# A change to a kernel

A Trainium2 kernel in raw Bass. Each change is traced through the code before it is run; then its result is given, and at the end why.

## The inputs

From the reference program:

~~~python
D_MODEL = 1024
BATCH = 1
SEQ = 512
DEPTH = 2
HEAD_DIM = 64
ROPE_DIMS = HEAD_DIM // 4
ROPE_THETA = 500000.0
Q_BLOCK = 128
CONV_W = 3
CONV_WIDTH = 512
DIFF_HEADS = 4
DIFF_V_DIM = 2 * HEAD_DIM
NSA_HEADS = 8
NSA_GROUPS = 2
NSA_HPG = NSA_HEADS // NSA_GROUPS
CMP_BLOCK = 32
CMP_STRIDE = 16
SEL_BLOCK = 64
SEL_TOPK = 16
N_LOCAL_SEL = 2
WINDOW = 512
PHI_HIDDEN = 128
BRANCH_WIDTH = 512
N_BRANCHES = 3
D_FF = 2816
ALPHA = (2 * DEPTH) ** 0.25
BETA = (8 * DEPTH) ** -0.25
LN_EPS = 1e-5
NEG = -1e30
BIG = 1e30
COL_SIZES = (CONV_WIDTH, CONV_WIDTH, CONV_WIDTH,
             DIFF_HEADS * 2 * HEAD_DIM, DIFF_HEADS * 2 * HEAD_DIM, DIFF_HEADS * DIFF_V_DIM,
             NSA_HEADS * HEAD_DIM, 6 * NSA_GROUPS * HEAD_DIM, N_BRANCHES * NSA_HEADS,
             N_BRANCHES * D_MODEL)
D_IN = sum(COL_SIZES)
SPLIT_POINTS = tuple(int(c) for c in np.cumsum(COL_SIZES)[:-1])
N_MIXERS = 2
N_A_LAYERS = (DEPTH + 1) // 2
N_B_LAYERS = DEPTH // 2
RMS_EPS = 1e-6
def setup_inputs(seed=0):
    out = dict(first_inputs(seed))
    for name, value in second_inputs(seed + 1).items():
        if name != "x":
            out[name + "_2"] = value
    return out
def setup_inputs(seed=0):
    import zlib
    import numpy as np
    out = dict(_drawn_inputs(seed))
    spreads = {}
    factors = {'diff_lambda': 2.957,
     'diff_subln': 6.569,
     'ffn_conv_b': 3.234,
     'a_gate_b_2': 8.0,
     'b_w1_2': 8.0,
     'b_w2_2': 8.0,
     'b_a0_2': 3.055,
     'b_a1_2': 3.023,
     'b_a2_2': 3.154,
     'b_gn_b_2': 8.0,
     'nsa_cmp_pos': 4.416,
     'a_conv_b_2': 3.256,
     'a_b_out_2': 3.48}
    for name, (base, spread) in spreads.items():
        noise = np.random.default_rng([zlib.crc32(name.encode()), seed]).standard_normal(out[name].shape)
        drawn = base * np.exp(spread * noise) if base else spread * noise
        out[name] = __import__('jax').numpy.asarray(drawn.astype(out[name].dtype))
    for name, factor in factors.items():
        out[name] = (out[name] * factor).astype(out[name].dtype)
    return out
~~~

## The kernel

This version passes the check below. Parts that the changes do not touch are left out, as marked.

~~~python
import concourse.bass as bass
from concourse import mybir
from concourse.alu_op_type import AluOpType as ALU
from contextlib import ExitStack
import math
import numpy as np
F32 = mybir.dt.float32
F32R = mybir.dt.float32r
ACT = mybir.ActivationFunctionType
AXX = mybir.AxisListType.X
P = 128
S = 512
D = 1024
KT = D // P
ST = S // P
DEPTH = 2
HD = 64
DH = 4
NH = 8
NG = 2
HPG = NH // NG
CMP_BLOCK, CMP_STRIDE = 32, 16
NCMP = (S - CMP_BLOCK) // CMP_STRIDE + 1
DFF = 2816
FT = DFF // P
ALPHA = (2 * DEPTH) ** 0.25
LN_EPS = 1e-5
NEG = -1e30
SCALE = HD ** -0.5
RING = 4
CHUNK = 8 * P
C_Z, C_DV, C_VSG, C_PHI, C_MERGE, C_WO, C_UP, C_DOWN = 28, 4, 4, 4, 36, 8, 2 * FT, 24
B_Z = 0
B_VSG = B_Z + C_Z
B_PHI = B_VSG + C_VSG
B_DV = B_PHI + C_PHI
B_MERGE = B_DV + C_DV
B_WO = B_MERGE + C_MERGE
B_UP = B_WO + C_WO
# ... lines 40 to 45 stand in the diff
def rot_bank(r):
    return 4 + r % 4 if r < R_NQ else 6 + r % 2
VSG_N = 2 * P + 3 * NH
PCOL = {}
_at = 0
for _name, _n in (("conv_a", 12), ("subln", 1), ("ln1_g", 8), ("ln1_b", 8), ("ln2_g", 8), ("ln2_b", 8),
                  ("up_w", 2 * FT * 3), ("up_b", 2 * FT), ("pos", 2 * CMP_BLOCK), ("phi_w2k", P), ("phi_w2v", HD),
                  ("lam", 4 * HD), ("lam_init", 1), ("lam_keep", 1)):
    PCOL[_name] = (_at, _n)
    _at += _n
NPAR = _at
CCOL = {}
_at = 0
for _name, _n in (("ident", P), ("rot", P), ("maskneg", P), ("mean", P), ("cmask", ST * NCMP),
                  ("cvalid", ST * NCMP), ("cos", S), ("sin", S), ("eps", 1)):
    CCOL[_name] = (_at, _n)
    _at += _n
NCST = _at
S2 = 256
MH, MT = 4, 2
MEM_TURNED = (6, 4, 4, 4)
F2T = 4 * KT
RMS_EPS, GN_EPS = 1e-6, 64e-5
LRU_C = 8.0
K0 = math.exp(-0.5)
RC = S // P
QU = 4
RU = RC * KT * 2 // QU
SUB = 32
C_LRU_IN, C_LRU_GATE, C_LRU_OUT = 16, 4, 8
C_RKV, C_LORA, C_RWO = 24, 4, 8
C_MQ, C_MK, C_MV, C_MO = 8, 8, 8, 8
HALF = F2T // 2
C_HUP, C_HDN = HALF, 2 * KT
B_MFF = C_MQ + C_MK + C_MV + C_MO
C_TAIL = B_MFF + 2 * (C_HUP + C_HDN)
B_LRU = DEPTH * CPL
B_TAIL0 = B_LRU + C_LRU_IN + C_LRU_GATE + C_LRU_OUT
B_RWKV = B_TAIL0 + C_TAIL
B_LORA = B_RWKV + KT
B_V = B_LORA + C_LORA
B_R = B_V + KT
B_RWO = B_R + KT
B_TAIL1 = B_RWO + C_RWO
N_CHUNKS = B_TAIL1 + C_TAIL
SPLIT_RUNS = ((B_LRU, C_LRU_IN), (B_LRU + C_LRU_IN + C_LRU_GATE, C_LRU_OUT + C_TAIL),
              (B_TAIL1 - C_RWO, C_RWO + C_TAIL))
SPL = CPL - C_PHI
def n_split(c):
    if c < CPL:
        return c if c <= B_PHI else c - C_PHI
    return DEPTH * SPL + sum(min(max(c - b, 0), n) for b, n in SPLIT_RUNS)
HI0 = KT
SRC = {n: KT * i for i, n in enumerate(("lru_in", "lru_out", "q0", "o0", "up0", "rwo", "q1", "o1", "up1"))}
NHR = D // HD
P2COL = {}
_at = 0
for _name, _n in (("ln", 2 * 6 * KT), ("mem_norm", KT), ("conv_w", 4 * KT), ("conv_b", KT), ("b_in", 2 * KT),
                  ("gate_b", 2 * KT), ("lam", KT), ("b_out", KT), ("mu", 6 * KT), ("w0", KT), ("a0", KT), ("k_k", KT),
                  ("k_a", KT), ("r_k", KT), ("gn_g", KT), ("gn_b", KT), ("rms_eps", 1), ("gn_eps", 1)):
    P2COL[_name] = (_at, _n)
    _at += _n
NPAR2 = _at
C2COL = {}
# ... lines 110 to 114 left out
UNITS = [("diff", qi, hp) for qi in range(ST) for hp in range(DH // 2)] + \
        [(b, qi, w) for b in (0, 1) for qi in range(ST) for w in range(HPG // 2)]
# ... lines 117 to 126 left out
def build(nc, a, out, stop=None):
    ctx = ExitStack()
    with ctx:
# ... lines 130 to 133 left out
        ps = ctx.enter_context(nc.psum_tensor("ps", [P, 8, 512], F32))
# ... lines 135 to 158 left out
        NB = NG * NCMP
# ... lines 160 to 180 left out
        VSG = sb("VSG", [P, ST, VSG_N])
# ... lines 182 to 187 left out
        H = sb("PHI", [P, 2, NG, NCMP])
        KCC = sb("KCC", [P, 32])
        VCC = sb("VCC", [32, NG, HD])
        CS = sb("CS", [P, ST, NH, NCMP])
# ... lines 192 to 210 left out
        tokc = sem("tokc")
# ... lines 212 to 216 left out
        cs_step = sem("cs_step")
# ... lines 218 to 255 left out
        YC_ADD = LE[:].rearrange("p a b c t -> p (a b c t)")[:, 0:HPG * HD]
# ... lines 257 to 265 left out
        CSF = CS[:].rearrange("p t h n -> p (t h n)")
# ... lines 267 to 366 left out
        def _(pe):
# ... lines 368 to 416 left out
            def tokens(split, j, part, n):
                pe.wait_ge(w_lo, split + 1)
                for t in range(ST):
                    for e in range(2):
                        k, c = 2 * part + e, slice(t * P, t * P + P)
                        ins = three(ps[:, t, 0:n], XH[:, k, c], XL[:, k, c], RH[:, j, e * 512:e * 512 + n],
                                    RL[:, j, e * 512:e * 512 + n], k == 0, k == KT - 1)
                ins.then_inc(used, 1)
            def shift(l, i):
                pe.wait_ge(ln["dve"], (l * 2 + i) * 3 + LN_FIRST)
                mm(ps[:, 4, :], cst("mean"), X[:, 0, :], start=True, stop=True).then_inc(ln["sums"], 1)
            def sums(l, i):
                at = l * 2 + i
                pe.wait_ge(ln["dve"], at * LN_DVE + LN_SUM)
                mm(ps[:, 4, :], cst("mean"), RS[:], start=True, stop=False)
                pe.wait_ge(ln["qadd"], at * (KT - 3) + KT - 3)
                mm(ps[:, 5, :], cst("mean"), QSUM, start=True, stop=False)
            def sums_of(l, i, n):
                at, last = l * 2 + i, n == KT - 1
                pe.wait_ge(ln["xc"], at * KT + n + 1)
                ins = mm(ps[:, 4, :], cst("mean"), X[:, n, :], start=False, stop=last)
                if last:
                    ins.then_inc(ln["sums"], 1)
                pe.wait_ge(ln["act"], at * LN_ACT + n + 1)
                ins = mm(ps[:, 5, :], cst("mean"), SQ[n % 2], start=False, stop=last)
                if last:
                    ins.then_inc(ln["sums"], 1)
            def scores(l, u):
                kind, qi, which = UNITS[u]
                W = (qi + 1) * P
                if u > 0:
                    pe.wait_ge(at_exp, l * NU + u)
                for m in ((0, 1, 2, 3) if kind == "diff" else (0, 2, 1, 3)):
                    if kind == "diff":
                        h, o = 2 * which + m // 2, (m % 2) * HD
                        q, k = Z[o:o + HD, Z_DQ + h, qi * P:W], Z[o:o + HD, Z_DK + h, 0:W]
                    else:
                        o, r = (m // 2) * HD, 2 * which + m % 2
                        q, k = Z[o:o + HD, Z_NQ + r, qi * P:W], Z[o:o + HD, Z_KS + kind, 0:W]
                    mm(ps[:, m, 0:W], q, k, start=True, stop=False)
                for m in range(4):
                    ins = mm(ps[:, m, qi * P:W], CONST_R[:, 0:P], CONST_R[:, P:2 * P], start=False, stop=True)
                ins.then_inc(at_sc, 1)
            def turn(l, u, i):
                kind, qi, which = UNITS[u]
                t = HEADS_BEFORE[u] + i
                if i == 0:
                    if kind == "diff":
                        pe.wait_ge(at_comb, l * (NU // 3) + u + 1)
                    else:
                        pe.wait_ge(at_exp, l * NU + u + 1)
                if i >= 2:
                    pe.wait_ge(at_pta, l * 2 * NU + 2 * u + i - 1)
                elif U_CS <= u < U_SEL:
                    pe.wait_ge(cs_pt, l * ST + u - U_CS + 1)
                elif u > U_SEL:
                    pe.wait_ge(at_ptd, l * 2 * (NU - U_SEL) + 2 * (u - 1 - U_SEL) + i + 1)
                elif u > 0:
                    pe.wait_ge(at_pta, l * 2 * NU + 2 * (u - 1) + i + 1)
                m = 2 * i if kind == "diff" else i
                for kb in range(qi + 1):
                    ins = nc.tensor.transpose(ps[:, 4 + t % 2, kb * P:kb * P + P],
                                              PROB[:, (u % 2) * 4 + m, kb * P:kb * P + P], cst("ident"))
                ins.then_inc(at_tr, 1)
            def values(l, u, i):
                kind, qi, which = UNITS[u]
# ... lines 483 to 489 stand in the diff
                        pe.wait_ge(at_out, l * NU + u)
                if i < 2:
                    pe.wait_ge(at_pta, l * 2 * NU + 2 * u + i + 1)
                else:
                    pe.wait_ge(at_ptd, l * 2 * (NU - U_SEL) + 2 * (u - U_SEL) + i - 1)
                for kb in range(qi + 1):
                    if kind == "diff":
                        h = 2 * which + i
                        o, v = ps[:, 6, i * P:i * P + P], DV[:, kb, h * P:h * P + P]
                    else:
                        c = kind * P + (i // 2) * HD
                        o, v = ps[:, 6, i * HD:i * HD + HD], VSG[:, kb, c:c + HD]
                    ins = mm(o, PT[:, t % 4, kb * P:kb * P + P], v, start=(kb == 0), stop=(kb == qi))
                ins.then_inc(at_av, 1)
            for l in range(DEPTH):
                Q = l * (CPL // RING)
                W0 = l * SPL
                first_quad(W0, 0, XH, XL, x_ready, l * 16, 2, (zc, l * C_Z), 2 if l == 0 else RING - 1)
                with pe.Fori(1, Z_DQ // RING) as i:
                    for j in range(RING):
                        pe.wait_ge(zc, l * C_Z + i * RING + (j + 1))
                        product(W0 + i * RING + j, j, j, XH, XL)
                def rotate(r0, r1):
                    for r in range(r0, r1):
                        if r > R_NQ:
                            pe.wait_ge(rope, l * NR + r - 1)
                        elif r >= 4:
                            pe.wait_ge(rope, l * NR + r - 3)
                        mm(ps[:, rot_bank(r), :], cst("rot"), Z[:, ROPE_TILES[r], :], start=True, stop=True).then_inc(rot, 1)
                pe.wait_ge(cst_in, 16)
                pe.wait_ge(const_r, 1)
                for q in range(Z_DQ // RING, C_Z // RING):
                    for j in range(RING):
                        pe.wait_ge(zc, l * C_Z + q * RING + (j + 1))
                        product(W0 + q * RING + j, j, j, XH, XL)
                    if Z_DQ // RING < q < C_Z // RING - 1:
# ... lines 526 to 535 stand in the diff
                    kv, j = c // 2, (B_PHI + c) % RING
                    arrived(Q + (B_PHI + c) // RING, j)
                    for e in range(8):
                        ins = mm(ps[0:NB, 4 + kv, 0:P], BLK[:, kv, c % 2, e, :], w(j, e),
                                 start=(c % 2 == 0 and e == 0), stop=(c % 2 == 1 and e == 7))
                    ins.then_inc(used, 1)
                rotate(R_NQ + 2, NR)
                pe.wait_ge(tokc, l * 8 + 4)
                for j in range(2):
                    tokens(W0 + n_split(B_DV + j), j, j, DH * P)
                pe.wait_ge(rope, l * NR + NR)
                pe.wait_ge(cmp_step, l * 6 + 2)
                for kv in range(2):
                    ins = nc.tensor.transpose(ps[:, 6, kv * NB:kv * NB + NB], HB[:, kv, :], cst("ident")[0:NB, 0:NB])
                ins.then_inc(cmp_step, 1)
                tokens(W0 + n_split(B_DV + 2), 2, 2, DH * P)
                pe.wait_ge(cmp_step, l * 6 + 4)
                for g in range(NG):
                    mm(ps[:, 4, g * 32:g * 32 + NCMP], par("phi_w2k"), H[:, 0, g, :], start=True, stop=True)
                    ins = mm(ps[0:NCMP, 5, g * HD:g * HD + HD], H[:, 1, g, :], par("phi_w2v"), start=True, stop=True)
                ins.then_inc(cmp_step, 1)
                tokens(W0 + n_split(B_DV + 3), 3, 3, DH * P)
                pe.wait_ge(cmp_step, l * 6 + 6)
                for qi in range(ST):
                    for g in range(NG):
                        for r in range(HPG):
# ... lines 562 to 572 stand in the diff
                    ins.then_inc(cs_tr, 1)
                def values_cs(u, qi):
                    pe.wait_ge(cs_pt, l * ST + qi + 1)
                    pe.wait_ge(at_out, l * NU + u)
                    for h in range(NH):
                        e = SCR[0:NCMP, qi % 2 * 2 + h // 4, (h % 4) * P:(h % 4) * P + P]
                        ins = mm(ps[:, 6, h * HD:h * HD + HD], e, VCC[0:NCMP, h // HPG, :], start=True, stop=True)
                    ins.then_inc(cs_av, 1)
                for u in range(NU):
                    if u + 1 < NU:
                        scores(l, u + 1)
# ... lines 584 to 590 stand in the diff
                    if U_CS <= u < U_SEL:
                        values_cs(u, u - U_CS)
                    n = HEADS_OF[u]
                    turn(l, u, 0)
                    for i in range(n):
                        if i + 1 < n:
                            turn(l, u, i + 1)
                        values(l, u, i)
                pe.wait_ge(yb_step, l * 4 + 4)
                for c in range(4):
                    for t in range(ST):
                        ins = nc.tensor.transpose(ps[:, c, t * P:t * P + P], YB[:, t, c, :], cst("ident"))
                    ins.then_inc(ytr, 1)
                pe.wait_ge(at_out, l * NU + NU)
                pe.wait_ge(sg, l * NGATE + NGATE)
                for c in range(4):
                    for t in range(ST):
                        ins = nc.tensor.transpose(ps[:, 4 + c, t * P:t * P + P],
                                                  YC[:, t, 2 * c:2 * c + 2, :].rearrange("p h d -> p (h d)"), cst("ident"))
                    ins.then_inc(ytr, 1)
                def branch(b, p, c):
                    pe.wait_ge(w_lo, W0 + (n_split(B_BR) + c + 1))
                    for e in range(2):
                        n = 2 * p + e
                        pe.wait_ge(mg, l * 24 + b * 8 + n + 1)
                        for k in range(4):
                            ins = three(ps[:, n % 4, :], wh(c % RING, e * 4 + k), wl(c % RING, e * 4 + k),
                                        YH[b * 4 + k], YLs[b * 4 + k], k == 0, k == 3)
                    ins.then_inc(used, 1)
                pe.wait_ge(y_lo, l * Y_N + 8)
                for b in range(3):
                    if b == 2:
                        pe.wait_ge(y_lo, l * Y_N + 12)
                    for p in range(4):
                        branch(b, p, 4 * b + p)
                first_quad(W0 + n_split(B_WO), 0, MR, ML, y_lo, l * Y_N + 12, 1, (mg, l * 24 + 24), skewed=True)
                shift(l, 0)
                for j in range(RING):
                    pe.wait_ge(x1pre, l * RING + RING + (j + 1))
                    product(W0 + (n_split(B_WO) + RING + j), j, j, MR, ML)
                sums(l, 0)
                sums_of(l, 0, KT - 2)
                sums_of(l, 0, KT - 1)
                first_quad(W0 + n_split(B_UP), 0, XH, XL, x1, l * KT, 1, (up_c, l * C_UP))
                with pe.Fori(1, C_UP // RING) as i:
                    for j in range(RING):
                        pe.wait_ge(up_c, l * C_UP + i * RING + (j + 1))
                        product(W0 + i * RING + (n_split(B_UP) + j), j, j, XH, XL)
                for i in range(2):
                    if i == 1:
                        shift(l, 1)
                    for n in range(4):
                        pe.wait_ge(up_c, l * C_UP + C_UP + n + 1)
                        pe.wait_ge(x2pre, l * RING + (i * RING + n + 1))
                        last = i == 1 and n == RING - 1
                        if last:
                            sums(l, 1)
                        for c in range(3):
                            f = 3 * n + c
                            pe.wait_ge(up_h, l * FT + min(8 * c + 8, FT) + 2)
                            pe.wait_ge(w_lo, W0 + (i * 12 + n_split(B_DOWN) + f + 1))
                            for k in range(8 * c, min(8 * c + 8, FT)):
                                if last and k == FT - 2:
                                    sums_of(l, 1, KT - 2)
# ... lines 655 to 953 left out
            def right_side(u, rows, last):
                B, o, n0, t, c = unit(u)
                tokens = slice(t.start + rows.start, t.start + rows.stop)
                for n in range(2):
                    mm(ps[rows, o + n, 0:P], AR[:, 1, n0 + n, tokens], B["sh"][:, n].rearrange("p h i -> p (h i)"), start=True, stop=False)
# ... lines 959 to 1041 left out
        def _(act):
# ... lines 1043 to 1099 left out
            last_slot(0)
            act.wait_ge(cst_in, 16)
            for l in range(DEPTH):
                C, Q = l * CPL, l * (CPL // RING)
                act.wait_ge(x_ready, l * 16 + 16)
                act.dma_start(PAR[:], a["par"][l]).then_inc(par_in, 16)
                for j in range(RING):
                    act.wait_ge(used, C + j + 1)
                    if j:
                        ahead(Q, j)
                    av(Z[:, j, :], ps[:, j, :], ACT.Copy).then_inc(zc, 1)
                with act.Fori(1, Z_NQ // RING) as i:
                    for j in range(RING):
                        act.wait_ge(used, C + i * RING + (j + 1))
                        ahead(Q + i, j)
                        av(Z[:, bass.ds(i * RING + j, 1), :], ps[:, j:j + 1, :], ACT.Copy).then_inc(zc, 1)
                for q, first in ((Z_NQ // RING, Z_KC), (Z_NQ // RING + 1, Z_NQ)):
                    for j in range(RING):
                        act.wait_ge(used, C + q * RING + (j + 1))
                        ahead(Q + q, j)
                        av(Z[:, first + j, :], ps[:, j, :], ACT.Copy).then_inc(zc, 1)
                def passed(c):
                    act.wait_ge(used, C + c + 1)
                    if not B_PHI <= c + 3 < B_DV:
                        round_chunk(Q + (c + 3) // RING, (c + 3) % RING)
                act.wait_ge(rope, l * NR + R_KC + 1)
                for r in range(2):
                    act.dma_start(SWAP[(1 - r) * HD:(1 - r) * HD + HD, :, :], Z[r * HD:r * HD + HD, Z_KC:Z_VC + 1, :]).then_inc(kv_swap, 16)
                for c in range(B_VSG, B_PHI):
                    passed(c)
                for t in range(ST):
                    av(VSG[:, t, :], ps[:, t, 0:VSG_N], ACT.Copy).then_inc(tokc, 1)
                act.wait_ge(tokc, l * 8 + 4)
                av(GSIG[:].rearrange("p t b h -> p t (b h)"), VSG[:, :, 2 * P:VSG_N], ACT.Sigmoid).then_inc(gsig, 1)
                for c in range(B_PHI, B_DV):
                    passed(c)
                for kv in range(2):
                    av(HB[:, kv, :], ps[0:NB, 4 + kv, 0:P], ACT.Gelu).then_inc(cmp_step, 1)
                for c in range(B_DV, B_MERGE):
                    passed(c)
                for t in range(ST):
                    av(DV[:, t, :], ps[:, t, :], ACT.Copy).then_inc(tokc, 1)
                act.wait_ge(lam_step, l * 2 + 1)
                av(LAM[:, 2 * HD + 2:2 * HD + 4], LAM[:, 2 * HD:2 * HD + 2], ACT.Exp).then_inc(lam_step, 1)
                def turned(u):
                    W = (UNITS[u][1] + 1) * P
                    for i in range(2):
                        t = HEADS_BEFORE[u] + i
                        act.wait_ge(at_tr, l * NHEADS + t + 1)
                        if t >= 4:
                            act.wait_ge(at_av, l * NHEADS + t - 3)
                        av(PT[:, t % 4, 0:W], ps[:, 4 + t % 2, 0:W], ACT.Copy).then_inc(at_pta, 1)
                def exps(u):
                    W = (UNITS[u][1] + 1) * P
                    act.wait_ge(at_max, l * NU + u + 1)
                    if u >= 2:
                        act.wait_ge(at_av, l * NHEADS + HEADS_BEFORE[u - 1])
                    for m in range(4):
                        ins = av(PROB[:, (u % 2) * 4 + m, 0:W], ps[:, m, 0:W], ACT.Exp, bias=AM[:, u % 2, 1, m:m + 1],
                                 scale=SCALE, accum_out=AM[:, u % 2, 2, m:m + 1])
                    ins.then_inc(at_exp, 1)
                def gate(g):
                    act.wait_ge(used, C + B_MERGE + g + 1)
# ... lines 1163 to 1169 stand in the diff
                        qi = u - U_CS
                        act.wait_ge(cs_tr, l * ST + qi + 1)
                        if qi >= 2:
                            act.wait_ge(cs_av, l * ST + qi - 1)
                        av(SCR[0:NCMP, 2 * (qi % 2):2 * (qi % 2) + 2, :], ps[0:NCMP, 4:6, :], ACT.Copy).then_inc(cs_pt, 1)
                    if u + 1 < NU:
                        exps(u + 1)
                    turned(u)
                    gate(u)
                    if u == U_SEL + 3:
                        act.wait_ge(at_out, l * NU + U_SEL)
                        av(SCR[:, 0:4, :], YB.rearrange("p t h d -> p t (h d)"), ACT.Square).then_inc(yb_step, 1)
                        for c in range(4):
                            av(YH[c], Y[:, c, :], ACT.Copy).then_inc(y_hi, 1)
                    if u == U_SEL + 5:
                        act.wait_ge(yb_step, l * 4 + 2)
                        av(MS[:, 1, :], MS[:, 0, :], ACT.Sqrt, bias=cst("eps"), scale=1.0 / P).then_inc(yb_step, 1)
                for c in range(8):
                    act.wait_ge(ytr, l * 8 + c + 1)
                    kw = {"scale": LAM[:, 2 * HD + 6:2 * HD + 7]} if c < 4 else {}
                    av(YH[4 + c], ps[:, c, :], ACT.Copy, **kw).then_inc(y_hi, 1)
                def merged_high(*tiles):
                    for n in tiles:
                        act.wait_ge(mg, l * 24 + 4 + 16 + n + 1)
                        av(MR[n], M[n], ACT.Copy).then_inc(y_hi, 1)
                for c in range(12):
                    act.wait_ge(used, C + B_BR + c + 1)
                    ahead(Q + (B_BR + c) // RING, c % RING)
                    if c >= 9:
                        merged_high(2 * (c - 9), 2 * (c - 9) + 1)
                last_slot(Q + B_WO // RING)
                merged_high(6, 7)
                for c in range(C_WO):
                    act.wait_ge(used, C + B_WO + c + 1)
                    if c >= RING:
                        squared(l, 0, c)
                    if c:
                        ahead(Q + (B_WO + c) // RING, c % RING)
                    if c == RING - 1:
                        for n in range(RING):
                            squared(l, 0, n)
                layer_norm(l, 0, "ln1_b", Q + B_UP // RING)
                def up(i, first):
                    for e in range(2):
                        act.wait_ge(up_h, l * FT + i * 2 + (e + 1))
                        for v in range(2):
                            j = 2 * e + v
                            act.wait_ge(used, C + B_UP + i * RING + (j + 1))
                            if j or not first:
                                ahead(Q + B_UP // RING + i, j)
                            f = i * 2 + (e + v * FT)
                            av(T1[:, j, :], ps[:, j, :], ACT.Identity, bias=PAR[:, bass.ds(f + PCOL["up_b"][0], 1)],
                               scale=PAR[:, bass.ds(f + (PCOL["up_w"][0] + 2 * 2 * FT), 1)]).then_inc(up_a, 1)
                        act.wait_ge(up_c, l * C_UP + i * RING + (2 * e + 5))
                        av(T1[:, 4 + e, :], T1[:, 2 * e, :], ACT.Gelu).then_inc(up_g, 1)
                up(0, True)
                with act.Fori(1, C_UP // RING) as i:
                    up(i, False)
                for c in range(C_DOWN):
                    act.wait_ge(used, C + (B_DOWN + c + 1))
                    if c % 3 == 2 and c // 3 >= RING:
                        squared(l, 1, c // 3)
                    ahead(Q + (B_DOWN + c) // RING, c % RING)
# ... lines 1233 to 1629 left out
        def _(dve):
# ... lines 1631 to 1705 left out
            def maxima(l, u):
                W = (UNITS[u][1] + 1) * P
                dve.wait_ge(at_sc, l * NU + u + 1)
                v.tensor_reduce(AM[:, u % 2, 0, :], ps[:, 0:4, 0:W], AXX, ALU.max)
                dve.drain()
                ts(AM[:, u % 2, 1, :], AM[:, u % 2, 0, :], -SCALE, None, ALU.mult).then_inc(at_max, 1)
# ... lines 1712 to 1731 left out
            def unit_heads(t, w):
                return t.rearrange("p (g w r) -> p w g r", g=NG, w=HPG // 2)[:, w]
# ... lines 1734 to 1741 left out
            def outputs(l, u):
# ... lines 1743 to 1747 left out
                else:
                    o = YC_ADD.rearrange("p (h d) -> p h d", h=HPG)
                    tt(o, ps[:, 6, 0:HPG * HD].rearrange("p (h d) -> p h d", h=HPG),
                       AM[:, u % 2, 3, :].unsqueeze(2).to_broadcast([P, HPG, HD]), ALU.mult)
                    dve.drain()
                    y = YC[:, qi].rearrange("p (g w r) d -> p w g (r d)", g=NG, w=HPG // 2)[:, which]
                    tt(y, y, YC_ADD.rearrange("p (g e) -> p g e", g=NG), ALU.add).then_inc(at_out, 1)
            for n in range(KT):
                dve.wait_ge(src_hi, n + 1)
                remainder(XL[:, n, :], X[:, n, :], XHF[:, n, :], x_ready, 2)
            dve.wait_ge(cst_in, 16)
            v.tensor_copy(CONST_R[:, 0:P], cst("ident"))
            v.tensor_copy(CONST_R[:, P:2 * P], cst("maskneg")).then_inc(const_r, 1)
            for l in range(DEPTH):
                C = l * CPL
                dve.wait_ge(par_in, l * 16 + 16)
                lam4 = par("lam").rearrange("p (a b d) -> p a b d", a=2, b=2)
                tt(LAM[:, 0:2 * HD].rearrange("p (a d) -> p a d", a=2), lam4[:, :, 0, :], lam4[:, :, 1, :], ALU.mult)
                dve.drain()
                v.tensor_reduce(LAM[:, 2 * HD:2 * HD + 2], LAM[:, 0:2 * HD].rearrange("p (a d) -> p a d", a=2), AXX, ALU.add).then_inc(lam_step, 1)
                ts(LAM[:, 2 * HD + 6:2 * HD + 7], par("subln"), par("lam_keep"), None, ALU.mult)
                dve.wait_ge(zc, l * C_Z + 4 + Z_DQ)
                for c in range(4):
                    tt(SCR[:, 4 + c, :], Z[:, Z_AC + c, :], Z[:, Z_AV + c, :], ALU.mult)
                dve.drain()
                for c in range(4):
                    ts(Y[:, c, :], SCR[:, 4 + c, :], par("conv_a", 8 + c, 1), None, ALU.mult)
                for k in (1, 0):
                    dve.drain()
                    for c in range(4):
                        y = Y[:, c, 2 - k:S]
                        stt(y, SCR[:, 4 + c, 0:S - 2 + k], par("conv_a", 4 * k + c, 1), y, ALU.mult, ALU.add)
                dve.drain()
                for c in range(4):
                    tt(Y[:, c, :], Y[:, c, :], Z[:, Z_AB + c, :], ALU.mult)
                dve.drain()
                def turn(first, end):
                    for r in range(first, end):
                        t = ROPE_TILES[r]
                        dve.wait_ge(rot, l * NR + r + 1)
                        tt(SCR[:, 4 + r % 2, :], ps[:, rot_bank(r), :], cst("sin"), ALU.mult)
                        tt(Z[:, t, :], Z[:, t, :], cst("cos"), ALU.mult)
                        dve.drain()
                        tt(Z[:, t, :], Z[:, t, :], SCR[:, 4 + r % 2, :], ALU.add).then_inc(rope, 1)
                turn(0, R_NQ)
                dve.wait_ge(kv_swap, l * 32 + 32)
                for kv in range(2):
                    for half in range(2):
                        p0 = PCOL["pos"][0] + kv * CMP_BLOCK + half * CMP_STRIDE
                        for g in range(NG):
                            for odd in range(2):
                                r = slice(odd * HD, odd * HD + HD)
                                src = Z[r, Z_KC + kv, :] if g == odd else SWAP[r, kv, :]
                                src = src.rearrange("p (n e two) -> p n e two", e=8, two=2)[:, half:half + NCMP, :, odd]
                                pos = PAR[r, p0 + odd:p0 + CMP_STRIDE:2].unsqueeze(1).to_broadcast([HD, NCMP, 8])
                                ins = tt(BLK[r, kv, half, :, g * NCMP:g * NCMP + NCMP].rearrange("p e n -> p n e"), src, pos, ALU.add)
                ins.then_inc(cmpin, 1)
                turn(R_NQ, NR)
                dve.wait_ge(cmp_step, l * 6 + 3)
                v.tensor_copy(H[:], ps[:, 6, 0:2 * NB].rearrange("p (a g n) -> p a g n", a=2, g=NG)).then_inc(cmp_step, 1)
                dve.wait_ge(cmp_step, l * 6 + 5)
                for g in range(NG):
                    o = g * HD
                    v.tensor_copy(KCC[o:o + HD, 0:NCMP], ps[o:o + HD, 4, g * 32:g * 32 + NCMP])
                v.tensor_copy(VCC[0:NCMP, :, :], ps[0:NCMP, 5, 0:NG * HD].rearrange("p (g d) -> p g d", g=NG)).then_inc(cmp_step, 1)
                dve.wait_ge(lam_step, l * 2 + 2)
# ... lines 1814 to 1835 stand in the diff
                        ins = tt(CS[:, qi], CS[:, qi], cv[:, qi].unsqueeze(1).to_broadcast([P, NH, NCMP]), ALU.mult)
                    ins.then_inc(cs_step, 1)
                    v.reciprocal(CM[:, 2, :], CM[:, 1, :])
                    dve.drain()
                    dve.wait_ge(gsig, l + 1)
                    c2, c3 = [CM[:, i, :].rearrange("p (t h) -> p t h", t=ST) for i in (2, 3)]
                    tt(c3, c2, GSIG[:, :, 0, :], ALU.mult)
                def compressed_output(qi):
                    dve.wait_ge(cs_av, l * ST + qi + 1)
                    tt(YC[:, qi], ps[:, 6, :].rearrange("p (h d) -> p h d", h=NH),
                       CM[:, 3, qi * NH:qi * NH + NH].unsqueeze(2).to_broadcast([P, NH, HD]), ALU.mult).then_inc(cs_out, 1)
                compressed_sums()
                for u in range(NU):
                    factors(l, u)
                    if u + 1 < NU:
                        maxima(l, u + 1)
                    if U_CS <= u < U_SEL:
                        compressed_output(u - U_CS)
                    turned(l, u)
                    outputs(l, u)
                    if u == U_SEL + 4:
                        dve.wait_ge(yb_step, l * 4 + 1)
                        v.tensor_reduce(MS[:, 0, :], SCR[:, 0:4, :].rearrange("p t (h d) -> p (t h) d", h=DH), AXX, ALU.add).then_inc(yb_step, 1)
                        for c in range(4):
                            dve.wait_ge(y_hi, l * Y_N + c + 1)
                            remainder(YLs[c], Y[:, c, :], YH[c].bitcast(F32), y_lo)
                    if u == U_SEL + 6:
                        dve.wait_ge(yb_step, l * 4 + 3)
                        v.reciprocal(MS[:, 1, :], MS[:, 1, :])
                        dve.drain()
                        ybf = YB.rearrange("p t h d -> p (t h) d")
                        tt(ybf, ybf, MS[:, 1, :].unsqueeze(2).to_broadcast([P, ST * DH, P]), ALU.mult).then_inc(yb_step, 1)
                for c in range(8):
                    dve.wait_ge(y_hi, l * Y_N + 4 + c + 1)
                    hi = YH[4 + c].bitcast(F32)
                    if c < 4:
                        stt(YLs[4 + c], ps[:, c, :], LAM[:, 2 * HD + 6:2 * HD + 7], hi, ALU.mult, ALU.subtract).then_inc(y_lo, 1)
                    else:
                        remainder(YLs[4 + c], ps[:, c, :], hi, y_lo)
                def merged_low(n):
                    dve.wait_ge(y_hi, l * Y_N + 12 + n + 1)
                    remainder(ML[n], M[n], MR[n].bitcast(F32), y_lo)
                for b in range(3):
                    for n in range(KT):
                        if b == 2 and n >= 4:
                            merged_low(n - 4)
                        g = GATES[b * KT + n]
                        dve.wait_ge(sg, l * NGATE + b * KT + n + 1)
                        dve.wait_ge(used, C + B_BR + b * 4 + n // 2 + 1)
                        ins = tt(g, g, ps[:, n % 4, :], ALU.mult)
                        if b > 0:
                            dve.drain()
                            ins = tt(M[n], M[n], g, ALU.add)
                        ins.then_inc(mg, 1)
                for n in range(4, KT):
                    merged_low(n)
                whole_residual(l, 0, C + B_WO, 1, x1pre)
                layer_norm(l, 0, "ln1_g", "ln1_b", x1, 1)
                with dve.Fori(0, C_UP // RING) as i:
                    for e in range(2):
                        for b in range(2):
                            j = 2 * e + b
                            dve.wait_ge(up_a, l * C_UP + i * RING + (j + 1))
                            f = i * 2 + (e + b * FT)
# ... lines 1900 to 1959 left out
            def tail(l):
# ... lines 1961 to 1976 left out
                for qi in range(ST):
# ... lines 1978 to 1983 left out
                    tt(p, p, AM[:, qi % 2, 3, :].unsqueeze(2).to_broadcast([P, MH, S2]), ALU.mult).then_inc(m_p, 1)
# ... lines 1985 to 2112 left out
            def heads_channels():
                own = cst("ident")[0:NHR, 0:NHR].unsqueeze(2).to_broadcast([NHR, NHR, HD])
# ... lines 2115 to 2124 left out
            def decay(n):
# ... lines 2126 to 2130 left out
                v.tensor_copy(MID[:, 0:2, n, :], t4[:, :, P // 2 - 1].unsqueeze(1).to_broadcast([P, 2, RC]))
                tt(MID[:, 2, n, :], t4[:, :, P - 1], t4[:, :, P // 2 - 1], ALU.subtract)
                tt(N[:, n, :].rearrange("p (c t) -> p c t", c=RC), t4, t4[:, :, P // 2 - 1:P // 2].to_broadcast([P, RC, P]),
# ... lines 2134 to 2167 left out
            def solve(i, first, end):
                m = SOLVE[:, i]
                for s in range(first, end):
# ... lines 2171 to 2175 left out
                    tt(t, m[:, s, s + 1:SUB].unsqueeze(2).to_broadcast([P, rows, cols]),
                       m[:, s, 0:cols].unsqueeze(1).to_broadcast([P, rows, cols]), ALU.mult)
# ... lines 2178 to 2197 left out
            def masked(u, bank, ready, mask, dst, done):
                B, o, n0, t, c = unit(u)
                dve.wait_ge(rw[ready], u + 1)
                m = cst2(mask).rearrange("p (a t) -> p a t", a=2).unsqueeze(1).to_broadcast([P, 2, 2, P])
# ... lines 2202 to 2204 left out
            def per_head(t):
                return t.unsqueeze(2).to_broadcast([P, QU, HD])
# ... lines 2207 to 2237 left out
            def state(u):
# ... lines 2239 to 2249 left out
                tt(st, st, MID[:, 2, n0:n0 + 2, c:c + 1].to_broadcast([P, 2, HD]), ALU.mult).then_inc(rw["st"], 1)
            def state_in(u):
                B, o, n0, t, c = unit(u)
                for h in range(2):
                    rows = slice(h * HD, h * HD + HD)
                    ins = tt(B["sh"][rows, :, h, :], STATE[rows, n0:n0 + 2, :], MID[rows, 1, n0:n0 + 2, c:c + 1].to_broadcast([HD, 2, HD]), ALU.mult)
# ... lines 2256 to 2288 left out
        def _(pool):
# ... lines 2290 to 2296 left out
            for l in range(DEPTH):
                W0 = l * SPL
                remainders(W0, B_PHI // RING)
                remainders(W0 + n_split(B_DV), (CPL - B_DV) // RING)
            for first, n in SPLIT_RUNS[:2]:
                remainders(n_split(first), n // RING)
            for n in range(KT):
                pool.wait_ge(rw["ext"], n + 1)
                d = STAGE[:, n % 2].rearrange("p c h t -> p (c h) t")
                nc.gpsimd.tensor_tensor(d, d, cst2("upper").unsqueeze(1).to_broadcast([P, 2 * RC, SUB]), ALU.mult).then_inc(rw["cut"], 1)
            pool.wait_ge(rw["hat"], KT)
            nc.gpsimd.memset(X0, 0.0)
            nc.gpsimd.tensor_copy(ZI, cst("ident").unsqueeze(1).to_broadcast([P, QU, P]))
# ... lines 2310 to 2312 left out
            for u in range(RU):
# ... lines 2314 to 2318 left out
                for b in range(P // SUB):
                    rows = slice(b * SUB, b * SUB + SUB)
                    ins = nc.gpsimd.tensor_tensor(X0[rows, :, rows], DIAG[c][rows, h:h + QU, :],
                                                  cst2("lower")[rows].unsqueeze(1).to_broadcast([SUB, QU, SUB]), ALU.mult)
# ... lines 2323 to 2342 left out
def first_weights(i, l):
    w = i["w_in"][l]
    col = lambda s, n: w[:, s:s + n]
    q = col(3072, 512).reshape(D, NG, HPG, HD).transpose(0, 2, 1, 3).reshape(D, 512)
# ... lines 2347 to 2414 left out
def constants():
# ... lines 2416 to 2428 left out
    valid = (np.arange(NCMP) * CMP_STRIDE + CMP_BLOCK - 1)[None, None, :] <= t
# ... lines 2430 to 2454 left out
~~~

## The check

Each version is built for the chip and then run in the instruction-level simulator with its race detector on. The run must end, and the outputs must be finite and agree with the reference within bounds. A version can fail by a data race, a semaphore race, a deadlock, NaN or inf, wrong values, a read of memory that it has not written, or a refusal by the build. The simulator fills memory that was never written with NaN and refuses most reads of bytes that still belong to an earlier tile.

## Change 1, to the kernel above

~~~diff
--- before.py
+++ after.py
@@ -40,6 +40,7 @@
 B_DOWN = B_UP + C_UP
 CPL = B_DOWN + C_DOWN
 Z_AB, Z_AC, Z_AV, Z_DQ, Z_DK, Z_NQ, Z_KC, Z_VC, Z_KS, Z_KW = 0, 4, 8, 12, 16, 20, 24, 25, 26, 27
+CS_STEPS = 8
 ROPE_TILES = list(range(Z_DQ, Z_NQ)) + [Z_KC, Z_KS, Z_KW] + list(range(Z_NQ, Z_KC))
 NR = len(ROPE_TILES)
 R_KC, R_NQ = ROPE_TILES.index(Z_KC), ROPE_TILES.index(Z_NQ)
@@ -483,7 +484,7 @@
                 t = HEADS_BEFORE[u] + i
                 if i == 0:
                     if u == 0:
-                        pe.wait_ge(cs_step, l * 4 + 2)
+                        pe.wait_ge(cs_step, l * CS_STEPS + 5)
                     elif U_CS <= u < U_SEL:
                         pe.wait_ge(cs_out, l * ST + u - U_CS + 1)
                     else:
@@ -526,10 +527,9 @@
                         rotate((q - 1) * RING - Z_DQ, q * RING - Z_DQ)
                 rotate(R_KC, R_NQ)
                 pe.wait_ge(zc, l * C_Z + C_Z + 4)
-                tokens(W0 + B_VSG, 0, 0, VSG_N)
+                for j in range(RING):
+                    tokens(W0 + (B_VSG + j), j, j, VSG_N)
                 rotate(R_NQ, R_NQ + 2)
-                for j in range(1, RING):
-                    tokens(W0 + (B_VSG + j), j, j, VSG_N)
                 pe.wait_ge(rope, l * NR + R_NQ)
                 pe.wait_ge(cmpin, l + 1)
                 for c in range(C_PHI):
@@ -562,11 +562,12 @@
                             c = qi * P + r * 32
                             ins = mm(ps[:, 6 + g, c:c + NCMP], Z[g * HD:g * HD + HD, Z_NQ + r, qi * P:qi * P + P],
                                      KCC[g * HD:g * HD + HD, 0:NCMP], start=True, stop=True)
-                ins.then_inc(cs_step, 1)
-                pe.wait_ge(tokc, l * 8 + 8)
-                scores(l, 0)
+                    ins.then_inc(cs_step, 1)
+                    if qi == 2:
+                        pe.wait_ge(tokc, l * 8 + 8)
+                        scores(l, 0)
                 def turn_cs(u, qi):
-                    pe.wait_ge(cs_step, l * 4 + 4)
+                    pe.wait_ge(cs_step, l * CS_STEPS + 8)
                     pe.wait_ge(at_pta, l * 2 * NU + 2 * u)
                     for h in range(NH):
                         ins = nc.tensor.transpose(ps[0:NCMP, 4 + h // 4, (h % 4) * P:(h % 4) * P + P], CS[:, qi, h, :], cst("ident"))
@@ -584,7 +585,7 @@
                     if U_CS <= u < U_SEL:
                         turn_cs(u, u - U_CS)
                     if u == 0:
-                        pe.wait_ge(cs_step, l * 4 + 2)
+                        pe.wait_ge(cs_step, l * CS_STEPS + 5)
                     else:
                         pe.wait_ge(sg, l * NGATE + u)
                     product(W0 + (n_split(B_MERGE) + u), u % RING, 7, XH, XL)
@@ -1163,7 +1164,7 @@
                     ahead(Q + (B_MERGE + g) // RING, g % RING)
                     av(GATES[g], ps[:, 7, :], ACT.Sigmoid).then_inc(sg, 1)
                 exps(0)
-                act.wait_ge(cs_step, l * 4 + 2)
+                act.wait_ge(cs_step, l * CS_STEPS + 6)
                 av(CS[:], CS[:], ACT.Exp, scale=SCALE).then_inc(cs_step, 1)
                 for u in range(NU):
                     if U_CS <= u < U_SEL:
@@ -1814,22 +1815,24 @@
                 tt(LAM[:, 2 * HD + 4:2 * HD + 5], LAM[:, 2 * HD + 3:2 * HD + 4], LAM[:, 2 * HD + 2:2 * HD + 3], ALU.subtract)
                 dve.drain()
                 tt(LAM[:, 2 * HD + 5:2 * HD + 6], LAM[:, 2 * HD + 4:2 * HD + 5], par("lam_init"), ALU.subtract)
-                dve.wait_ge(cs_step, l * 4 + 1)
                 cm = cst("cmask").rearrange("p (t n) -> p t n", t=ST)
                 cv = cst("cvalid").rearrange("p (t n) -> p t n", t=ST)
                 for qi in range(ST):
+                    if qi == 3:
+                        maxima(l, 0)
+                    dve.wait_ge(cs_step, l * CS_STEPS + qi + 1)
                     for g in range(NG):
-                        tt(CS[:, qi, g * HPG:g * HPG + HPG, :],
-                           ps[:, 6 + g, qi * P:qi * P + P].rearrange("p (h n) -> p h n", h=HPG)[:, :, 0:NCMP],
-                           cm[:, qi].unsqueeze(1).to_broadcast([P, HPG, NCMP]), ALU.add)
+                        ins = tt(CS[:, qi, g * HPG:g * HPG + HPG, :],
+                                 ps[:, 6 + g, qi * P:qi * P + P].rearrange("p (h n) -> p h n", h=HPG)[:, :, 0:NCMP],
+                                 cm[:, qi].unsqueeze(1).to_broadcast([P, HPG, NCMP]), ALU.add)
+                ins.then_inc(cs_step, 1)
                 dve.drain()
                 csf = CS[:].rearrange("p t h n -> p (t h) n")
                 v.tensor_reduce(CM[:, 0, :], csf, AXX, ALU.max)
                 dve.drain()
                 tt(csf, csf, CM[:, 0, :].unsqueeze(2).to_broadcast([P, ST * NH, NCMP]), ALU.subtract).then_inc(cs_step, 1)
-                maxima(l, 0)
                 def compressed_sums():
-                    dve.wait_ge(cs_step, l * 4 + 3)
+                    dve.wait_ge(cs_step, l * CS_STEPS + 7)
                     v.tensor_reduce(CM[:, 1, :], csf, AXX, ALU.add)
                     dve.drain()
                     for qi in range(ST):
~~~

### Trace

**Step 1. The hunks in order.**
- `CS_STEPS = 8` is a new constant.
- `values`: the wait at u == 0 becomes `cs_step >= l*8+5`; it guards PSUM bank 6.
- Tokens: the four `B_VSG` chunks now run together, before `rotate(R_NQ, R_NQ + 2)`. Banks 0-3 and 6/7, `used`, `w_lo`, `rot`.
- Compressed scores: `then_inc(cs_step, 1)` moves inside the `qi` loop. `scores(l, 0)` with its `tokc` wait moves to just after qi == 2. `turn_cs` waits for 8.
- Merge product for u == 0 (bank 7): waits for 5.
- ACT: the exponent over `CS` waits for 6.
- DVE: a wait for `qi + 1` in each trip, `maxima(l, 0)` at qi == 3, a new increment after the loop, and `compressed_sums` waits for 7.

**Step 2. Do the counts of `cs_step` close?** Layer 0: PE adds 1, 2, 3, 4, one per `qi`. DVE adds the fifth after its loop, on the last `tt`, and the sixth on the subtraction. ACT adds the seventh on the exponent, and `compressed_sums` adds the eighth with `ins.then_inc(cs_step, 1)`. The total is 8, so layer 1 starts at 8 and its targets are 9 to 16.

Could a DVE increment meet one of the waits for 1 to 4? DVE's own first increment comes after its wait for 4, so only PE supplies those values. The fifth to eighth are chained: DVE after 4, DVE again in order, ACT after 6, DVE after 7. PE cannot add the next layer's first increment early, because `turn_cs` waits for 8 in this layer. There is no semaphore race here.

**Step 3. Can the token move hang?** `ROPE_TILES` has 8 + 3 + 4 = 15 entries, so R_KC = 8 and R_NQ = 11. Before the tokens PE has already issued rotations 8, 9 and 10. ACT waits for `rope >= R_KC + 1`, that is 9, before `passed(28)`. DVE produces that in `turn(0, R_NQ)` from rotations already issued. `passed(28)` then rounds chunk 31, which the fourth token chunk needs, and of PE's token chunks it requires only `used` from the first. None of these needs rotation 11 or 12.

Those two rotations use banks 7 and 6, while the tokens accumulate in banks 0-3, so grouping the four chunks does not disturb an accumulation. `rotate` keeps its own `rope` waits. The move closes. The bodies of `ahead` and `round_chunk` are left out.

**Step 4. Can the move of `scores(l, 0)` hang or overwrite banks 0-3?** It still follows `pe.wait_ge(tokc, l * 8 + 8)`, the fourth DV copy by ACT. ACT makes those copies after `passed(c)` for the DV chunks, all of which PE has finished issuing before this loop. DVE at qi == 3 waits for `at_sc`, which PE signals between its trips 2 and 3. PE needs nothing from DVE there, because u == 0 skips the `at_exp` wait. `maxima` drains between its reduction and its `ts`, and `at_max` rides on the `ts`. ACT's `exps(0)` reads banks 0-3 only after that, and `scores(l, 1)` waits for `at_exp`. There is no cycle and no early overwrite.

**Step 5. Are banks 6 and 7 free when reused?** `values` and the first merge product wait for 5, which DVE posts on the g == 1 add at qi == 3. VectorE's queue is strict FIFO, and this is its last read of either bank, so later PE writes are covered. The ends of the loop are safe.

**Step 6. What orders PE and DVE inside the `qi` loop?** PE's trip qi writes `ps[:, 6 + g, c:c + NCMP]` with c = qi*128 + r*32, for both g. DVE's trip qi reads `ps[:, 6 + g, qi * P:qi * P + P]`, taking 31 of every 32 columns. One bank is 512 fp32 columns, so all four trips of one g share one bank: bank 6 for g = 0, bank 7 for g = 1.

First trip: PE writes columns 0-126 of both banks and brings `cs_step` to 1. DVE passes its wait for 1 and reads columns 0-127 of bank 6. PE's next instructions are the eight matmuls of qi == 1, which write columns 128-254 of banks 6 and 7. Between PE's trips 0 and 1 there is no wait at all. Nothing PE waits for reports that DVE's add is done.

Middle trip: after the third increment DVE may read columns 256-383 while PE waits for `tokc` and issues `scores(l, 0)` into banks 0-3.

Last trip: PE writes columns 384-510 with no wait on DVE's qi == 2 adds. DVE's `maxima` at qi == 3 reads only banks 0-3 and so does not meet this write.

The bytes are disjoint, so is the pair harmless? The Trainium skill's PSUM page says TensorE writing and VectorE reading one bank in one 32-partition quadrant at the same time raises `PSUM_COLLISION`, disjoint columns included, and that readers can get wrong data. The matmuls have a 128-column stationary operand and so write all 128 partitions; DVE reads all 128. Every quadrant is shared. The old code had one increment after all 32 matmuls, so DVE began only when PE had left both banks; that ordering is removed.

**Step 7. Would the accesses really overlap in time?** DVE's first add is released by the last matmul of trip 0, and PE goes straight on to eight short matmuls that alternate between banks 6 and 7. DVE may be late in arriving, with lambda work before the loop, but nothing forces that. At each trip the two streams are unordered. The accumulation bits do no harm, since each matmul has `start=True, stop=True` and stands alone.

**Step 8. Remaining places.** `CS` is written by trip and reduced after a `dve.drain()`. ACT's exponent follows the subtraction (6). PE's transposes of `CS` follow the eighth step. In layer 1 DVE's rewriting of `CS` follows PE increments issued after layer 0's transposes. No value fault is visible in the arithmetic.

**Step 9. Forecast.** The counts and the moved blocks hold. What stands is the unordered pair of step 6: PE's matmuls of trip qi + 1 against DVE's add of trip qi in banks 6 and 7. The columns differ, so only a check at bank level would report it, which leaves some doubt. The forecast is a failure by PSUM bank conflict, first in layer 0.

Verdict before the run: it fails with a data race (chance of passing: 29 in 100).

### Result

The version failed with a data race.

~~~text
PsumBankConflict: PSUM bank conflict (core 0): DVE READ(ps) and the earlier PE WRITE(ps) both use PSUM bank 6, partitions 0-31, and nothing orders them: the earlier instruction is PE instruction #953 and engine DVE is only synchronized with PE instructions through #925.
Prior Instruction I-1135 :  PE Matmult out=[dt.float32@ps_set+3552:[[4096, 128], [1, 31]]] in=[dt.float32@KCC_set:[[32, 64], [1, 31]], dt.float32@Z_54_set+12160:[[14336, 64], [1, 128]]] start_tensor_calc=True stop_tensor_calc=True tile_size=(64, 128) tile_position=(0, 0) 
Current Instruction I-19185 : DVE TensorTensor wait:S[cs_step]>=1 out=[dt.float32@CS_set:[[992, 128], [1, 124]]] in=[dt.float32@ps_set+3072:[[4096, 128], [32, 4], [1, 31]], dt.float32@CST_set+512:[[1785, 128], [0, 4], [1, 31]]] op=AluOpType.add 
~~~

## Trying a fix

Step 6 found this fault: DVE's add at `cs_step >= 1` reads bank 6 while PE #953, at column 480 and so from trip 3, is unordered. A repair must separate the overlapping trips by bank, keeping both `g` row tiles apart; banks 4 and 5 are free.

~~~diff
--- before.py
+++ after.py
@@ -561,5 +561,5 @@
                         for r in range(HPG):
                             c = qi * P + r * 32
-                            ins = mm(ps[:, 6 + g, c:c + NCMP], Z[g * HD:g * HD + HD, Z_NQ + r, qi * P:qi * P + P],
+                            ins = mm(ps[:, 4 + 2 * (qi // 3) + g, c:c + NCMP], Z[g * HD:g * HD + HD, Z_NQ + r, qi * P:qi * P + P],
                                      KCC[g * HD:g * HD + HD, 0:NCMP], start=True, stop=True)
                     ins.then_inc(cs_step, 1)
@@ -1821,8 +1821,8 @@
                     if qi == 3:
                         maxima(l, 0)
-                    dve.wait_ge(cs_step, l * CS_STEPS + qi + 1)
+                    dve.wait_ge(cs_step, l * CS_STEPS + max(qi + 1, 3))
                     for g in range(NG):
                         ins = tt(CS[:, qi, g * HPG:g * HPG + HPG, :],
-                                 ps[:, 6 + g, qi * P:qi * P + P].rearrange("p (h n) -> p h n", h=HPG)[:, :, 0:NCMP],
+                                 ps[:, 4 + 2 * (qi // 3) + g, qi * P:qi * P + P].rearrange("p (h n) -> p h n", h=HPG)[:, :, 0:NCMP],
                                  cm[:, qi].unsqueeze(1).to_broadcast([P, HPG, NCMP]), ALU.add)
                 ins.then_inc(cs_step, 1)
~~~

Trips 0 to 2 fill banks 4 and 5 before DVE reads them; the scores and trip 3 then use banks 0-3, 6 and 7. The increments are unchanged. Banks 4 and 5 are released by `cmp_step` 6, and the next write there, `turn(l, 0, 0)`, waits for `at_comb`, likely posted in the left-out `factors` after DVE's adds. That line and a fault hidden behind the first are the remaining risks. Chance of passing: 86 in 100.

The patched version passed the check.

The run confirms that the pair is gone and that no further fault shows in the simulator (the patched version was not run on a chip). The patch cures it: trip 3 now writes banks that DVE is not reading, and DVE's adds of trips 0 to 2 wait for 3, which follows the loop's last write to banks 4 and 5. Separate banks are not the only repair, as the try's "must" suggests: a wait for 4 before DVE's first add would also order the pair, but then no add could run under trip 3. It gives up DVE's adds of trips 0 and 1 under PE's trips 1 and 2. Two trips per bank pair, with waits for 2 and then for 4, would also separate them; that form was not run. That `at_comb` follows DVE's adds rests on left-out lines.

## Why change 1 failed

The deciding rule is the Trainium skill's, on its PSUM page: TensorE and VectorE must not use one bank and 32-partition quadrant at the same time, even at disjoint columns. Before the change, `ins.then_inc(cs_step, 1)` stood after all 32 matmuls, so DVE's reads followed every write. On a chip an actual overlap would raise `PSUM_COLLISION` and could give DVE wrong data; how often they would overlap was not run.

The trace in hindsight. Step 6 decided the verdict, and the forecast of a PSUM bank conflict in layer 0 came true. The write in the message is from trip 3 instead of trip 1, but the same missing order exposes both.

One detail of step 7 is wrong and does not bear on the verdict: the eight matmuls of a trip do not alternate between the banks. With `r` inside `g`, four go to the g = 0 bank and then four to the g = 1 bank. Its sentence that the streams are unordered at each trip is also too wide: DVE's adds at qi == 3 wait for 4 and so follow all 32 matmuls.

The doubt in step 9, whether a check works at bank level, is settled: it does. The counts of step 2 still hold in the patched version, with 8 increments per layer. The grouped token chunks and the places of `scores(l, 0)` and `maxima(l, 0)` remain there too, and the passing run agrees with steps 3 and 4. Step 3 left the bodies of `ahead` and `round_chunk` open.

To carry over. When one completion increment after a group of matmuls is split into one per slice, check whether the slices share a PSUM bank and quadrant; disjoint columns do not order the next slice's TensorE writes against another engine's read of the last.
